# A change to a kernel

A Trainium2 kernel in Tile for eight cores. Each change is traced through the code before it is run; then its result is given, and at the end why.

## The inputs

From the reference program:

~~~python
D_MODEL = 1024
BATCH = 1
SEQ = 1024
DEPTH = 1
MIX_WIDTH = D_MODEL
HG_WIDTH = MIX_WIDTH // 2
HG_HEAD_DIM = 128
HG_HEADS = HG_WIDTH // HG_HEAD_DIM
GL_WIDTH = MIX_WIDTH - HG_WIDTH
GL_HEADS = 4
GL_DV = GL_WIDTH // GL_HEADS
GL_DK = GL_DV // 2
GL_QK = GL_HEADS * GL_DK
GATE_RANK = 16
GATE_TAU = 16.0
CHUNK = 16
N_GROUPS = 8
EXPERTS_PER_GROUP = 8
N_EXPERTS = N_GROUPS * EXPERTS_PER_GROUP
TOP_K = 2
D_EXPERT = D_MODEL // 2
MOE_BLOCK = 128
DEEPNORM_ALPHA = (2.0 * DEPTH) ** 0.25
DEEPNORM_BETA = (8.0 * DEPTH) ** -0.25
LN_EPS = 1e-5
IN_SPLITS = (HG_WIDTH, HG_WIDTH, HG_WIDTH, HG_WIDTH, GL_QK, GL_QK, GL_WIDTH, GATE_RANK, GL_WIDTH)
IN_COLS = sum(IN_SPLITS)
kernel_name = 'hymba_hgrn2_gla_hmoe_deepnorm'
_drawn_inputs = setup_float32
def setup_float32(seed: int = 0) -> dict:
    key = jax.random.key(0)
    ks = jax.random.split(key, 20)
    L = DEPTH
    f32 = jnp.float32
    def nrm(k, shape, scale):
        return jax.random.normal(k, shape, f32) * scale
    col_scale = jnp.concatenate([jnp.full((n,), DEEPNORM_BETA if i in (2, 6) else 1.0, f32)
                                 for i, n in enumerate(IN_SPLITS)])
    return {
        'x': nrm(ks[0], (BATCH, SEQ, D_MODEL), 1.0),
        'w_in': nrm(ks[1], (L, D_MODEL, IN_COLS), D_MODEL ** -0.5) * col_scale,
        'w_a2': nrm(ks[2], (L, GATE_RANK, GL_QK), GATE_RANK ** -0.5),
        'b_a': nrm(ks[3], (L, GL_QK), 0.1),
        'lb_logits': nrm(ks[4], (L + 1, HG_WIDTH), 0.5),
        'norm_h': 1.0 + nrm(ks[5], (L, HG_WIDTH), 0.02),
        'norm_g': 1.0 + nrm(ks[6], (L, GL_WIDTH), 0.02),
        'w_out': nrm(ks[7], (L, MIX_WIDTH, D_MODEL), MIX_WIDTH ** -0.5 * DEEPNORM_BETA),
        'ln1_g': 1.0 + nrm(ks[8], (L, D_MODEL), 0.02),
        'ln1_b': nrm(ks[9], (L, D_MODEL), 0.02),
        'w_group_router': nrm(ks[10], (L, D_MODEL, N_GROUPS), D_MODEL ** -0.5),
        'w_expert_router': nrm(ks[11], (L, D_MODEL, N_EXPERTS), D_MODEL ** -0.5),
        'w_gate': nrm(ks[12], (L, N_EXPERTS, D_MODEL, D_EXPERT), D_MODEL ** -0.5 * DEEPNORM_BETA),
        'w_up': nrm(ks[13], (L, N_EXPERTS, D_MODEL, D_EXPERT), D_MODEL ** -0.5 * DEEPNORM_BETA),
        'w_down': nrm(ks[14], (L, N_EXPERTS, D_EXPERT, D_MODEL), D_EXPERT ** -0.5 * DEEPNORM_BETA),
        'ln2_g': 1.0 + nrm(ks[15], (L, D_MODEL), 0.02),
        'ln2_b': nrm(ks[16], (L, D_MODEL), 0.02),
    }
def setup_float32(seed=0):
    import zlib
    import numpy as np
    out = dict(_drawn_inputs(seed))
    spreads = {}
    factors = {'w_a2': 2.684,
     'b_a': 6.441,
     'norm_h': 8.0,
     'norm_g': 8.0,
     'ln1_g': 2.947,
     'ln1_b': 2.803,
     'ln2_g': 2.863,
     'ln2_b': 2.858}
    for name, (base, spread) in spreads.items():
        noise = np.random.default_rng([zlib.crc32(name.encode()), seed]).standard_normal(out[name].shape)
        drawn = base * np.exp(spread * noise) if base else spread * noise
        out[name] = __import__('jax').numpy.asarray(drawn.astype(out[name].dtype))
    for name, factor in factors.items():
        out[name] = (out[name] * factor).astype(out[name].dtype)
    return out
def setup_inputs():
    return {k: jnp.asarray(v).astype(jnp.bfloat16) for k, v in setup_float32(0).items()}
~~~

## The kernel

This version passes the check below. Parts that the changes do not touch are left out, as marked.

~~~python
import numpy as np
import concourse.bass as bass
from concourse import mybir
from concourse.replica_groups import get_dma_mask_from_physical, logical_to_physical_core_id
from concourse.libnrt import PhysicalAddress
AXES = ("core_a", "core_b", "hbm")
NC = 8
T, D = 1024, 1024
CE = 64
NB = 2
CAP = 16 * NB
ALPHA = 2.0 ** 0.25
EPS = 1e-5
NMETA = 16
ROW = D + NMETA
BF = mybir.dt.bfloat16
F32 = mybir.dt.float32
I32 = mybir.dt.int32
U32 = mybir.dt.uint32
U8 = mybir.dt.uint8
ALU = mybir.AluOpType
ACT = mybir.ActivationFunctionType
AX = mybir.AxisListType
GROUPS = [list(range(NC))]
def input_shard_spec():
    return {
        "w_gate": (None, AXES, None, None),
        "w_up": (None, AXES, None, None),
        "w_down": (None, AXES, None, None),
    }
def _const_table():
    cols = {}
    parts = []
    def add(name, a):
        a = np.asarray(a, np.float32)
        cols[name] = (sum(p.shape[1] for p in parts), a.shape[1])
        parts.append(a)
# ... lines 38 to 41 left out
    add("io8", np.tile(np.arange(8), (128, 1)))
    add("io32m", np.tile(np.arange(CAP) - 256, (128, 1)))
    add("ioCm", np.tile(np.arange(CE) - 256, (128, 1)))
    add("gsub", np.tile(np.repeat(np.arange(8), 8), (128, 1)))
# ... lines 46 to 61 left out
def kernel(tc, ins, outs):
# ... lines 63 to 66 left out
    sp = nc.sync
    V, A, G, PE = nc.vector, nc.scalar, nc.gpsimd, nc.tensor
# ... lines 69 to 71 left out
    with ExitStack() as es:
        kp = es.enter_context(tc.sbuf_pool(name="keep", bufs=1))
        wp = es.enter_context(tc.sbuf_pool(name="wts", bufs=1))
        ct = kp.tile([128, ctab.shape[1]], BF, name="ct")
        core = kp.tile([128, 8], F32, name="core")
        def C(name):
            o, n = cc[name]
            return ct[:, o:o + n]
        def core_col(i):
            return core[:, i:i + 1]
        xa = wp.tile([128, 8, 1024], BF, name="xa", tag="xa")
        w4 = wp.tile([128, 8, 512], BF, name="w4", tag="w4")
        wga = kp.tile([128, 8, 16], BF, name="wga")
        xr = x2.rearrange("(b p) d -> p b d", p=128)
        sp.dma_start(out=ct[:], in_=consts[:, :])
        sp.dma_start(out=xa[:, 0:2, :], in_=xr[:, 0:2, :])
        pid = nc.sync.partition_id()
        g = pid // 4
# ... lines 90 to 92 left out
        def off(e, lo, hi):
            return nc.s_assert_within(sp.snap(e), lo, hi, skip_runtime_bounds_check_because="a fixed function of the core index, which lies in range(8)")
        off_f = off(512 + hh * 128 + g * 1792 + m * 64, 0, 2560)
        off_q = off(hh * 128 + g * 2048 + m * 64, 0, 2304)
        wr = lambda o, n: w_in[:, bass.ds(o, n)].rearrange("(k p) c -> p k c", p=128)
        sp.dma_start(out=w4[:, :, 128:256], in_=wr(off_f, 128))
        sp.dma_start(out=xa[:, 2:4, :], in_=xr[:, 2:4, :])
        sp.dma_start(out=wga[:], in_=w_in[:, 3072:3088].rearrange("(k p) c -> p k c", p=128))
        pid_sp = off(pid * 1, 0, 7)
        sp.dma_start(out=core[:], in_=cores[bass.ds(pid_sp, 1), :, :].rearrange("o p c -> (o p) c"))
        sp.dma_start(out=w4[:, :, 0:128], in_=wr(off_q, 128))
        sp.dma_start(out=xa[:, 4:6, :], in_=xr[:, 4:6, :])
        off_a = off(h4 * 64, 0, 192)
        off_h = off(h4 * 128, 0, 384)
        a2r = kp.tile([128, 64], BF, name="a2r")
        V.memset(a2r[:], 0.0)
        sp.dma_start(out=a2r[64:80, :], in_=ins["w_a2"][0, :, bass.ds(off_a, 64)])
        bar = kp.tile([128, 1], BF, name="bar")
        V.memset(bar[:], 0.0)
        sp.dma_start(out=bar[0:64, :], in_=ins["b_a"][0, bass.ds(off_a, 64)].rearrange("(p o) -> p o", o=1))
        lbr = kp.tile([128, 2], BF, name="lbr")
        sp.dma_start(out=lbr[:], in_=ins["lb_logits"][:, bass.ds(off_h, 128)].rearrange("l p -> p l"))
        sp.dma_start(out=xa[:, 6:8, :], in_=xr[:, 6:8, :])
        off_v = off(1024 + h4 * 128 + g * 1536, 0, 3088)
        off_g = off(1536 + h4 * 128 + g * 1552, 0, 3472)
        sp.dma_start(out=w4[:, :, 256:384], in_=wr(off_v, 128))
        sp.dma_start(out=w4[:, :, 384:512], in_=wr(off_g, 128))
        gnr = kp.tile([128, 2], BF, name="gnr")
        sp.dma_start(out=gnr[:, 0:1], in_=ins["norm_h"][0, bass.ds(off_h, 128)].rearrange("(p o) -> p o", o=1))
        sp.dma_start(out=gnr[:, 1:2], in_=ins["norm_g"][0, bass.ds(off_h, 128)].rearrange("(p o) -> p o", o=1))
        off_t = off(pid * 128, 0, 896)
        wrg = kp.tile([128, 8, 8], BF, name="wrg")
        wre = kp.tile([128, 8, 64], BF, name="wre")
        xm = kp.tile([128, 1024], BF, name="xm")
        lnp = kp.tile([128, 2, 8], BF, name="lnp")
        lnr = kp.tile([4, 1024], BF, name="lnr")
        SLOT = [("A0", "B0"), ("A1", "B1"), ("A2", "B2"), ("xa", "w4"), ("A3", "B3"), ("xT", "B5"), ("A0", "B0"), ("A1", "B1")]
        wts = []
        chain = []
        def wdma(out, in_):
            i = sp.dma_start(out=out, in_=in_)
            if len(chain) >= 4:
                tc.add_manual_dep(i.ins, chain[-4].ins.name,
                                  mybir.DependencyInfo(mybir.DependencyClass.Sync, mybir.DependencyReason.DATA),
                                  reason="weight stream depth")
            chain.append(i)
        def load_expert(e, pool=None, poolA=None):
            ta, tb = SLOT[e]
            wgu = (poolA or pool or wp).tile([128, 2, 8, 512], BF, name=f"wgu{e}", tag=ta)
            wd = (pool or wp).tile([128, 4, 1024], BF, name=f"wd{e}", tag=tb)
            for j, n in enumerate(("w_gate", "w_up")):
                for k in range(0, 8, 2):
                    wdma(wgu[:, j, k:k + 2], ins[n][0, e].rearrange("(p k) f -> p k f", p=128)[:, k:k + 2])
            for k in range(4):
                wdma(wd[:, k], ins["w_down"][0, e, k * 128:(k + 1) * 128, :])
            wts.append((wgu, wd))
        load_expert(0)
        sp.dma_start(out=xm[:], in_=x2[bass.ds(off_t, 128), :])
        sp.dma_start(out=wrg[:], in_=ins["w_group_router"][0].rearrange("(p k) c -> p k c", p=128))
        sp.dma_start(out=wre[:], in_=ins["w_expert_router"][0].rearrange("(p k) c -> p k c", p=128))
        for i, n in enumerate(("ln1_g", "ln1_b")):
            sp.dma_start(out=lnp[:, i, :], in_=ins[n][0, :].rearrange("(p k) -> p k", p=128))
        for i, n in enumerate(("ln1_g", "ln1_b", "ln2_g", "ln2_b")):
            sp.dma_start(out=lnr[i:i + 1, :], in_=ins[n][:, :])
        onesb = kp.tile([128, 128], BF, name="onesb")
        V.memset(onesb[:], 1.0)
        rsel = kp.tile([4, 4, 128], BF, name="rsel")
        V.tensor_copy(rsel[:], C("ident")[0:4, 0:4].unsqueeze(2).to_broadcast([4, 4, 128]))
        zer = kp.tile([128, 128], BF, name="zer")
        V.memset(zer[:], 0.0)
        eps = kp.tile([128, 1], F32, name="eps")
        V.memset(eps[:], EPS)
        onesf = kp.tile([128, 128], F32, name="onesf")
        G.memset(onesf[:], 1.0 / D)
        identb, trib = C("ident"), C("tri")
        identf = kp.tile([128, 128], F32, name="identf")
        G.tensor_copy(identf[:], identb)
        warm = kp.tile([128, 1], F32, name="warm")
        A.preload_act_table_set("natural_log_exp_and_others")
        caus = kp.tile([128, 128], U8, name="caus")
        G.tensor_copy(caus[:], C("causal"))
        glam = kp.tile([128, 8, 16], U8, name="glam")
        V.tensor_copy(glam[:], core_col(4).unsqueeze(2).to_broadcast([128, 8, 16]))
        a2 = kp.tile([128, 128], BF, name="a2")
        V.memset(a2[:], 0.0)
        V.tensor_scalar(a2[:, 0:64], a2r[:], core_col(4), None, ALU.mult)
        bcol = kp.tile([128, 1], F32, name="bcol")
        V.tensor_scalar(bcol[:], bar[:], core_col(4), None, ALU.mult)
        lbd = kp.tile([128, 8], F32, name="lbd")
        V.tensor_tensor(lbd[:, 0:1], lbr[:, 1:2], lbr[:, 0:1], ALU.subtract)
# ... lines 183 to 185 left out
        V.reciprocal(lbd[:, 1:2], lbd[:, 1:2])
        V.tensor_tensor(lbd[:, 2:3], lbd[:, 1:2], core_col(0), ALU.mult)
        V.tensor_tensor(lbd[:, 3:4], core_col(0), lbd[:, 2:3], ALU.subtract)
        V.tensor_scalar(lbd[:, 4:5], lbd[:, 3:4], 1e-18, None, ALU.max)
        A.activation(lbd[:, 5:6], lbd[:, 4:5], ACT.Ln)
        Ahg, Bhg, lnB = lbd[:, 2:3], lbd[:, 3:4], lbd[:, 5:6]
        gain = kp.tile([128, 2], F32, name="gain")
        oT = kp.tile([128, 8, 128], BF, name="oT")
        orx = kp.tile([128, 8, 128], BF, name="orx")
        xT = wp.tile([128, 8, 1024], BF, name="xT", tag="xT")
        with tc.sbuf_pool(name="mix", bufs=1) as mp, tc.psum_pool(name="psA", bufs=1) as pA:
            def H4(name, tag=None, bufs=1, shape=(128, 512), dt=F32):
                return mp.tile(list(shape), dt, name=name, tag=tag or name, bufs=bufs)
            def H2(name, tag=None, bufs=1, shape=(128, 4, 128)):
                return mp.tile(list(shape), BF, name=name, tag=tag or name, bufs=bufs)
            bm = H2("bm")
            G.memset(bm[:], 1.0)
            G.memset(bm[:, :, 0:1], 0.0)
            wup = pA.tile([128, 512], F32, name="wup", tag="pm", bufs=3)
            for i in range(22):
                PE.matmul(wup[:, 0:128], lhsT=zer[:], rhs=onesb[:], start=True, stop=True)
            def pj(name):
                return pA.tile([128, 512], F32, name=name, tag="pj", bufs=3)
            def proj(lo, ts, name):
                p = pj(name)
                for k in range(8):
                    PE.matmul(p[:], lhsT=w4[:, k, lo:lo + 128], rhs=xT[:, k, ts], start=(k == 0), stop=(k == 7))
                return p
            st = [dict() for _ in range(2)]
            def transposes(h):
                for b in range(4 * h, 4 * h + 4):
                    pt = pA.tile([128, 8, 128], BF, name="pt", tag="pt", bufs=2)
                    for k in range(8):
                        PE.transpose(pt[:, k, :], xa[:, b, k * 128:(k + 1) * 128], identb)
                    (V.tensor_copy if b % 2 == 0 else A.copy)(xT[:, :, b * 128:(b + 1) * 128], pt[:])
            def qk(h):
                ts = slice(h * 512, h * 512 + 512)
                s = st[h]
                if h == 0:
                    V.copy_predicated(w4[:, :, 192:208], glam[:], wga[:])
                p1 = proj(128, ts, "p1")
                pgb = H2("pgb", shape=(128, 512))
                A.copy(pgb[:], p1[:])
                p2 = pj("p2")
                PE.matmul(p2[:], lhsT=a2[:], rhs=pgb[:], start=True, stop=True)
                p2s = H4("p2s")
                A.activation(p2s[:], p2[:], ACT.Identity, bias=bcol[:])
                s["kpv"] = H4("kpv", bufs=2)
                A.activation(s["kpv"][:], p1[:], ACT.Identity, scale=core_col(1), bias=Bhg)
                z = H4("z", bufs=2)
                V.scalar_tensor_tensor(z[:], p1[:], core_col(0), p2s[:], ALU.mult, ALU.add)
                s["z"] = z
            def qproj(h):
                s = st[h]
                pq = proj(0, slice(h * 512, h * 512 + 512), "pq")
                s["q"] = H4("q", bufs=2)
                A.activation(s["q"][:], pq[:], ACT.Identity, scale=core_col(2))
            def gates(h):
                s = st[h]
                z = s["z"]
                zm = H4("zm")
                V.tensor_scalar(zm[:], z[:], -40.0, None, ALU.max)
                ee = H4("ee")
                A.activation(ee[:], zm[:], ACT.Exp, scale=-1.0)
                l2 = H4("l2")
                A.activation(l2[:], ee[:], ACT.Ln, bias=1.0)
                l1 = H4("l1")
                A.activation(l1[:], ee[:], ACT.Ln, bias=1.0, scale=Ahg)
                sg = H4("sg")
                A.activation(sg[:], l2[:], ACT.Exp, scale=-1.0, bias=lnB)
                V.scalar_tensor_tensor(l2[:], z[:], core_col(6), l2[:], ALU.mult, ALU.max)
                V.tensor_tensor(l1[:], l1[:], l2[:], ALU.subtract)
                kk = s["kpv"]
                (G if h == 0 else V).tensor_tensor(kk[:], kk[:], sg[:], ALU.subtract)
                s["kk"] = kk
                bb = H4("bb", bufs=2, shape=(128, 4, 128))
                V.tensor_tensor_scan(bb[:].rearrange("p n c -> p (n c)"), bm[:].rearrange("p n c -> p (n c)"), l1[:], 0.0, ALU.mult, ALU.add)
                s["bb"] = bb
            def vproj(h):
                s = st[h]
                pv = pA.tile([128, 4, 128], F32, name="pv", tag="pj", bufs=3)
                for n in range(4):
                    b = 4 * h + n
                    for k in range(8):
                        PE.matmul(pv[:, n, :], lhsT=xT[:, k, b * 128:(b + 1) * 128], rhs=w4[:, k, 256:384], start=(k == 0), stop=(k == 7))
                v = H2("v", bufs=2)
                A.copy(v[:], pv[:])
                s["v"] = v
            def gproj(h):
                s = st[h]
                pg = proj(384, slice(h * 512, h * 512 + 512), "pg")
                gc = H4("gc", bufs=2)
                V.tensor_scalar(gc[:], pg[:], -40.0, None, ALU.max)
                ge = H4("ge")
                A.activation(ge[:], gc[:], ACT.Exp, scale=-1.0)
                A.activation(ge[:], ge[:], ACT.Ln, bias=1.0)
                A.activation(ge[:], ge[:], ACT.Exp, scale=-1.0)
                G.tensor_tensor(gc[:], gc[:], ge[:], ALU.mult)
                s["gT"] = gc
            def prep(h):
                s = st[h]
                bb = s["bb"]
                b4 = bb[:].rearrange("p n (i c) -> p n i c", c=16)
                mid = b4[:, :, :, 7]
                bE = bb[:].rearrange("p n (i c) -> p n i c", c=32)[:, :, :, 31]
                t0 = H4("t0", shape=(128, 4, 8, 16))
                V.tensor_tensor(t0[:], b4, mid.unsqueeze(3).to_broadcast([128, 4, 8, 16]), ALU.subtract)
                t0f = t0[:].rearrange("p n i c -> p (n i c)")
                tb = H4("tb", shape=(128, 4, 32), bufs=2)
                mp_ = mid.rearrange("p n (g e) -> p n g e", e=2)
                G.tensor_tensor(tb[:, :, 0:4], mp_[:, :, :, 1], mp_[:, :, :, 0], ALU.subtract)
                G.tensor_tensor(tb[:, :, 4:12].rearrange("p n (g e) -> p n g e", e=2), bE.unsqueeze(3).to_broadcast([128, 4, 4, 2]), mp_, ALU.subtract)
                G.tensor_copy(tb[:, :, 12:14], mid[:, :, 0:2])
                G.tensor_tensor(tb[:, :, 14:20].rearrange("p n (g e) -> p n g e", e=2), mp_[:, :, 1:4], bE[:, :, 0:3].unsqueeze(3).to_broadcast([128, 4, 3, 2]), ALU.subtract)
                G.tensor_tensor(tb[:, :, 29:30], bE[:, :, 1:2], bE[:, :, 0:1], ALU.subtract)
                G.tensor_tensor(tb[:, :, 30:32], bE[:, :, 2:3].to_broadcast([128, 4, 2]), bE[:, :, 0:2], ALU.subtract)
                G.tensor_tensor(tb[:, :, 20:24], bE[:, :, 3:4].to_broadcast([128, 4, 4]), bE, ALU.subtract)
                G.memset(tb[:, :, 24:25], 0.0)
                G.tensor_copy(tb[:, :, 25:29], bE)
                ek = H4("ek")
                A.activation(ek[:], t0f, ACT.Exp, scale=core_col(5))
                A.activation(tb[:], tb[:], ACT.Exp, scale=core_col(3))
                eq = H4("eq")
                A.activation(eq[:], t0f, ACT.Exp, scale=core_col(3))
                s["tb"] = tb
                eo = lambda t: t.rearrange("p (n g e c) -> p n g e c", n=4, g=4, e=2)
                ng = lambda t: t.rearrange("p n g c -> p (n g) c")
                kte = H2("kte", bufs=2, shape=(128, 4, 4, 16))
                kw = H2("kw", bufs=2, shape=(128, 4, 4, 2, 16))
                kg = H2("kg", bufs=2, shape=(128, 4, 4, 2, 16))
                bc = lambda t, n: t.unsqueeze(3).to_broadcast([128, 4, t.shape[2], n])
                V.tensor_tensor(kte[:], eo(ek[:])[:, :, :, 0], eo(s["kk"][:])[:, :, :, 0], ALU.mult)
                V.tensor_tensor(kw[:, :, :, 1], eo(ek[:])[:, :, :, 1], eo(s["kk"][:])[:, :, :, 1], ALU.mult)
                qh = H2("qh", bufs=2)
                (G if h == 0 else V).tensor_tensor(qh[:].rearrange("p n c -> p (n c)"), eq[:], s["q"][:], ALU.mult)
                tk = tb[:, :, 4:12].rearrange("p n (g e) -> p n g e", e=2)
                V.tensor_tensor(kw[:, :, :, 0], kte[:], bc(tb[:, :, 0:4], 16), ALU.mult)
                V.tensor_tensor(kg[:, :, :, 0], kte[:], bc(tk[:, :, :, 0], 16), ALU.mult)
                V.tensor_tensor(kg[:, :, :, 1], kw[:, :, :, 1], bc(tk[:, :, :, 1], 16), ALU.mult)
                kgf = kg[:].rearrange("p n g e c -> p n g (e c)")
                kx = H2("kx", bufs=2, shape=(128, 4, 3, 32))
                V.tensor_tensor(kx[:, :, 1:3], kgf[:, :, 0:2], bc(tb[:, :, 30:32], 32), ALU.mult)
                V.tensor_tensor(kx[:, :, 0:1], kgf[:, :, 0:1], bc(tb[:, :, 29:30], 32), ALU.mult)
                qg = H2("qg", bufs=2)
                G.tensor_tensor(qg[:].rearrange("p n (i c) -> p n i c", c=16), qh[:].rearrange("p n (i c) -> p n i c", c=16), bc(tb[:, :, 12:20], 16), ALU.mult)
                ke = H2("ke", bufs=2)
                G.tensor_tensor(ke[:].rearrange("p n (i c) -> p n i c", c=32), kgf, bc(tb[:, :, 20:24], 32), ALU.mult)
                qe = H2("qe", bufs=2)
                G.tensor_tensor(qe[:].rearrange("p n (i c) -> p n i c", c=32), qg[:].rearrange("p n (i c) -> p n i c", c=32), bc(tb[:, :, 24:28], 32), ALU.mult)
                s.update(qe=qe, ke=ke, qg=qg, qh=qh, kte=kte, kw=kw, kgf=kgf, kx=kx)
            def scores(h):
                s = st[h]
                scT = H2("scT", bufs=2)
                G.memset(scT[:], 0.0)
                psc = pA.tile([128, 4, 128], F32, name="psc", tag="pm", bufs=3)
                PE.matmul(psc[:].rearrange("p a b -> p (a b)"), lhsT=zer[:], rhs=bm[:].rearrange("p n c -> p (n c)"), start=True, stop=False, skip_group_check=True)
                cf = lambda t: t.rearrange("p e c -> p (e c)")
                def mm(r0, n, c0, lhsT, rhs):
                    PE.matmul(psc[r0:r0 + lhsT.shape[1], n, c0:c0 + rhs.shape[1]], lhsT=lhsT, rhs=rhs, start=False, stop=True, skip_group_check=True)
                qh, qg, kgf, kx = s["qh"], s["qg"], s["kgf"], s["kx"]
                for n in range(4):
                    for i in range(4):
                        mm(32 * i, n, 32 * i, s["kte"][:, n, i], qh[:, n, 32 * i:32 * i + 16])
                        mm(32 * i, n, 32 * i + 16, cf(s["kw"][:, n, i]), qh[:, n, 32 * i + 16:32 * i + 32])
                for n in range(4):
                    mm(0, n, 32, kgf[:, n, 0], qg[:, n, 32:64])
                    mm(32, n, 64, kgf[:, n, 1], qg[:, n, 64:96])
                    mm(64, n, 96, kgf[:, n, 2], qg[:, n, 96:128])
                    mm(0, n, 64, kx[:, n, 0], qg[:, n, 64:96])
                    mm(0, n, 96, cf(kx[:, n, 1:3]), qg[:, n, 96:128])
                V.copy_predicated(scT[:], caus[:].unsqueeze(1).to_broadcast([128, 4, 128]), psc[:])
                s["scT"] = scT
            def state(h):
                s = st[h]
                pk = pA.tile([128, 4, 128], BF, name="pk", tag="pt", bufs=2)
                for n in range(4):
                    PE.transpose(pk[:, n, :], s["ke"][:, n, :], identb)
                kT = H2("kT")
                A.copy(kT[:], pk[:])
                pu = pA.tile([128, 4, 128], F32, name="pu", tag="pm", bufs=3)
                for n in range(4):
                    PE.matmul(pu[:, n, :], lhsT=kT[:, n, :], rhs=s["v"][:, n, :], start=True, stop=True)
                s["pu"] = pu
                s["S"] = []
                for n in range(4):
                    if h == 1 and n == 3:
                        break
                    Sn = mp.tile([128, 128], F32, name="S", tag="S", bufs=3)
                    if h == 0 and n == 0:
                        V.tensor_copy(Sn[:], pu[:, n, :])
                    else:
                        V.scalar_tensor_tensor(Sn[:], Sst[0][:], s["tb"][:, n, 28:29], pu[:, n, :], ALU.mult, ALU.add)
                    Sb = mp.tile([128, 128], BF, name="Sb", tag="Sb", bufs=8)
                    A.copy(Sb[:], Sn[:])
                    Sst[0] = Sn
                    Sbs.append(Sb)
            Sbs = [None]
            Sst = [None, None]
            def output(h):
                s = st[h]
                po = pA.tile([128, 4, 128], F32, name="po", tag="pj", bufs=3)
                for n in range(4):
                    Sb = Sbs[4 * h + n]
                    PE.matmul(po[:, n, :], lhsT=s["v"][:, n, :], rhs=s["scT"][:, n, :], start=True, stop=Sb is None)
                    if Sb is not None:
                        PE.matmul(po[:, n, :], lhsT=Sb[:], rhs=s["qe"][:, n, :], start=False, stop=True)
                sq = H2("sq", shape=(128, 512))
                pof = po[:].rearrange("p n c -> p (n c)")
                A.activation(sq[:], pof, ACT.Square)
                pss = pA.tile([128, 512], F32, name="pss", tag="pm", bufs=3)
                PE.matmul(pss[:], lhsT=onesb[:], rhs=sq[:], start=True, stop=True)
                og = H4("og")
                V.tensor_tensor(og[:], pof, s["gT"][:], ALU.mult)
                rr = H4("rr")
                A.activation(rr[:], pss[:], ACT.Ln, scale=1.0 / 128, bias=eps[:])
                A.activation(rr[:], rr[:], ACT.Exp, scale=-0.5)
                V.scalar_tensor_tensor(oT[:, 4 * h:4 * h + 4, :].rearrange("p n c -> p (n c)"), og[:], gain[:, 1:2], rr[:], ALU.mult, ALU.mult)
            transposes(0)
            qk(0)
            transposes(1)
            gates(0)
            qk(1)
            qproj(0)
            prep(0)
            gates(1)
            qproj(1)
            vproj(0)
            V.tensor_scalar(gain[:, 0:1], gnr[:, 1:2], core_col(4), None, ALU.mult)
            V.scalar_tensor_tensor(gain[:, 1:2], gnr[:, 0:1], core_col(0), gain[:, 0:1], ALU.mult, ALU.add)
            wrf = kp.tile([128, 8, 72], F32, name="wrf")
            wrb = mp.tile([128, 8, 72], F32, name="wrb")
            lnpf = kp.tile([128, 2, 8], F32, name="lnpf")
            G.tensor_copy(lnpf[:], lnp[:])
            G.tensor_tensor(wrf[:, :, 0:8], wrg[:], lnpf[:, 0, :].unsqueeze(2).to_broadcast([128, 8, 8]), ALU.mult)
            G.tensor_tensor(wrf[:, :, 8:72], wre[:], lnpf[:, 0, :].unsqueeze(2).to_broadcast([128, 8, 64]), ALU.mult)
            G.tensor_tensor(wrb[:, :, 0:8], wrg[:], lnpf[:, 1, :].unsqueeze(2).to_broadcast([128, 8, 8]), ALU.mult)
            G.tensor_tensor(wrb[:, :, 8:72], wre[:], lnpf[:, 1, :].unsqueeze(2).to_broadcast([128, 8, 64]), ALU.mult)
            def router_prep():
                pcs = pA.tile([128, 2, 72], F32, name="pcs", tag="pm", bufs=3)
                for j, w in enumerate((wrf, wrb)):
                    for k in range(8):
                        PE.matmul(pcs[:, j, :], lhsT=onesf[:], rhs=w[:, k, :], start=(k == 0), stop=(k == 7))
                lcst = kp.tile([128, 72], F32, name="lcst")
                A.activation(lcst[:], pcs[:, 1, :], ACT.Copy, scale=float(D))
                wcm = kp.tile([128, 72], F32, name="wcm")
                A.copy(wcm[:], pcs[:, 0, :])
                G.tensor_tensor(wrf[:], wrf[:], wcm[:].unsqueeze(1).to_broadcast([128, 8, 72]), ALU.subtract)
                idh = kp.tile([128, 2, 128], BF, name="idh")
                a_hi = 1.1875
                G.tensor_scalar(idh[:, 0, :], C("ident"), a_hi, None, ALU.mult)
                G.tensor_scalar(idh[:, 1, :], C("ident"), ALPHA - a_hi, None, ALU.mult)
                return lcst, idh
            scores(0)
            state(0)
            gproj(0)
            vproj(1)
            prep(1)
            output(0)
            scores(1)
            state(1)
            gproj(1)
            output(1)
            lcst, idh = router_prep()
        wout = wp.tile([128, 8, 1024], BF, name="wout", tag="xT")
        load_expert(1)
        load_expert(2)
        sp.dma_start(out=wout[:], in_=ins["w_out"][0].rearrange("(k p) d -> p k d", p=128))
        load_expert(3)
        rp = es.enter_context(tc.sbuf_pool(name="post", bufs=1))
        load_expert(4, rp)
        def table_after(name, inst):
            p = A.preload_act_table_set(name)
            tc.add_manual_dep(p.ins, inst.ins.name, mybir.DependencyInfo(mybir.DependencyClass.Sync, mybir.DependencyReason.DATA),
                              reason="table set order")
        def keep_warm(pool, tag, lhsT, rhs, n):
            f = pool.tile([128, 512], F32, name="kw", tag=tag, bufs=2 if tag == "pgu" else 1)
            for _ in range(n):
                PE.matmul(f[:], lhsT=lhsT, rhs=rhs, start=True, stop=True)
        with tc.collective(replica_groups=GROUPS, shared_outs=[orx[:]], sems=1) as co:
            inc = co.remote_dma_broadcast_einops(orx[:], oT[:], remote_sem=co.sems[0], rearrange="R P S F -> S P R F")
            co.wait_inc(co.sems[0], inc, acquire=[orx[:]])
        T_ = lambda name, shape, dt=F32, **k: rp.tile(list(shape), dt, name=name, **k)
        def ln_stats(src, pfx):
            sx = T_(pfx + "st", (128, 2, 6))
            for i in range(2):
                V.bn_stats(sx[:, i, :], src(i))
            mv = T_(pfx + "mv", (128, 2))
            V.bn_aggr(mv[:], sx[:].rearrange("p a b -> p (a b)"))
            rs = T_(pfx + "rs", (128, 1))
            A.activation(rs[:], mv[:, 1:2], ACT.Ln, bias=eps[:])
            A.activation(rs[:], rs[:], ACT.Exp, scale=-0.5)
            return mv, rs
        zz = T_("zz", (128, 1024))
        xh = T_("xh", (128, ROW), BF)
        PT = T_("PT", (128, NB, 128), BF)
        xs = T_("xs", (128, NB, ROW), BF)
        xg = T_("xg", (128, NB, ROW), BF)
        P = T_("P", (128, NB, 8, 16), BF)
        with tc.psum_pool(name="psD", bufs=1) as pD:
            ph = [pD.tile([128, 512], F32, name=f"ph{hf}") for hf in range(2)]
            lnb = T_("lnb", (128, 3, 1024), BF)
            x1a = T_("x1a", (128, 1024))
            for i in range(4):
                for hf in range(2):
                    c5 = slice(hf * 512, hf * 512 + 512)
                    pl = pD.tile([128, 512], F32, name="pl", tag=f"px{hf}")
                    PE.matmul(pl[:], lhsT=rsel[:, i, :], rhs=lnr[:, c5], start=True, stop=True)
                    if i == 1:
                        A.activation(x1a[:, c5], pl[:], ACT.Copy, scale=ALPHA)
                    else:
                        (A.copy if i else V.tensor_copy)(lnb[:, (0, 0, 1, 2)[i], c5], pl[:])
            for hf in range(2):
                for j in range(2):
                    PE.matmul(ph[hf][:], lhsT=idh[:, j, :], rhs=xm[:, hf * 512:hf * 512 + 512], start=(j == 0), stop=False)
            for hf in range(2):
                for k in range(8):
                    PE.matmul(ph[hf][:], lhsT=orx[:, k, :], rhs=wout[:, k, hf * 512:hf * 512 + 512], start=False, stop=(k == 7))
                A.copy(zz[:, hf * 512:hf * 512 + 512], ph[hf][:])
            mv, rs = ln_stats(lambda i: ph[i][:], "l1")
            x1T = T_("x1T", (128, 8, 128))
            zk = zz[:].rearrange("p (d k) -> p k d", k=8)
            for hf in range(2):
                px = pD.tile([128, 4, 128], F32, name=f"px{hf}", tag=f"px{hf}")
                for k in range(4):
                    PE.transpose(px[:, k, :], zk[:, hf * 4 + k, :], identf[:])
                if hf == 0:
                    V.tensor_copy(x1T[:, 0:4, :], px[:])
                else:
                    A.copy(x1T[:, 4:8, :], px[:])
            pr = pD.tile([128, 72], F32, name="pr", tag="pr")
            for k in range(8):
                PE.matmul(pr[:], lhsT=x1T[:, k, :], rhs=wrf[:, k, :], start=(k == 0), stop=(k == 7))
            nmr = T_("nmr", (128, 1))
            V.scalar_tensor_tensor(nmr[:], mv[:, 0:1], -1.0, rs[:], ALU.mult, ALU.mult)
# ... lines 520 to 531 left out
            pp = pD.tile([128, 8], F32, name="pp", tag="pr")
# ... lines 533 to 569 left out
            for b in range(NB):
                lt = P[:, b, :, :].rearrange("p s i -> p (s i)")
                for hf in range(2):
                    px2 = pD.tile([128, 512], F32, name="px2", tag=f"ph{hf}")
                    PE.matmul(px2[:], lhsT=lt, rhs=xh[:, hf * 512:hf * 512 + 512], start=True, stop=True)
                    if hf == 0 or b == 0:
                        A.copy(xs[:, b, hf * 512:hf * 512 + 512], px2[:])
                    else:
                        V.tensor_copy(xs[:, b, 512:1024], px2[:])
                pmt = pD.tile([128, NMETA], F32, name="pmt", tag="pmt")
                PE.matmul(pmt[:], lhsT=lt, rhs=xh[:, 1024:ROW], start=True, stop=True)
                V.tensor_copy(xs[:, b, 1024:ROW], pmt[:])
            for b in range(NB):
                ptp = pD.tile([128, 128], BF, name="ptp", tag="ptp")
                PE.transpose(ptp[:], P[:, b, :, :].rearrange("p s i -> p (s i)"), identb)
                last = A.copy(PT[:, b, :], ptp[:])
        table_after("silu_and_others", last)
        load_expert(5, rp, wp)
        with tc.collective(replica_groups=GROUPS, shared_outs=[xg[:]], sems=1) as co:
            inc = co.remote_dma_broadcast_einops(xg[:], xs[:], remote_sem=co.sems[0], rearrange="R (S a) b c -> S (R a) b c")
            co.wait_inc(co.sems[0], inc, acquire=[xg[:]])
        Pe = T_("Pe", (128, NB, 8, CE), BF)
        Pw = Pe
        NS = 8 * CE
        xeT = T_("xeT", (128, 8, NS), BF)
        Q = T_("Q", (128, 4, NB, 128), BF)
        xgk = xg[:, :, 0:1024].rearrange("p b (d k) -> p b k d", k=8)
        ysend = T_("ysend", (128, NB, 1024), BF, tag="x1T")
        with tc.psum_pool(name="psG", bufs=1) as pG, tc.sbuf_pool(name="mo", bufs=2) as op:
            keep_warm(pG, "pgu", identb, xs[:, NB - 1, 512:1024], 6)
            pps = pG.tile([128, NB, 8], F32, name="pps", tag="py", bufs=2)
            for b in range(NB):
                PE.matmul(pps[:, b, :], lhsT=trib, rhs=xg[:, b, 1024:1032], start=True, stop=(b == 0))
                for b2 in range(b):
                    PE.matmul(pps[:, b, :], lhsT=onesb[:], rhs=xg[:, b2, 1024:1032], start=False, stop=(b2 == b - 1))
            pmb = T_("pmb", (128, NB, 8))
            V.scalar_tensor_tensor(pmb[:], xg[:, :, 1024:1032], -256.0, pps[:], ALU.mult, ALU.add)
            for eh in range(2):
                for b in range(NB):
                    V.tensor_tensor(Pe[:, b, 4 * eh:4 * eh + 4], C("ioCm").unsqueeze(1).to_broadcast([128, 4, CE]),
                                    pmb[:, b, 4 * eh:4 * eh + 4].unsqueeze(2).to_broadcast([128, 4, CE]), ALU.is_equal)
            for eh in range(2):
                cs = slice(eh * NS // 2, (eh + 1) * NS // 2)
                for k in range(8):
                    pxe = pG.tile([128, NS // 2], F32, name="pxe", tag=f"c{k % 4}")
                    for b in range(NB):
                        PE.matmul(pxe[:], lhsT=xgk[:, b, k, :], rhs=Pe[:, b, 4 * eh:4 * eh + 4].rearrange("p e c -> p (e c)"),
                                  start=(b == 0), stop=(b == NB - 1))
                    if k % 2 == 0:
                        V.tensor_scalar(xeT[:, k, cs], pxe[:], lnpf[:, 0, k:k + 1], lnpf[:, 1, k:k + 1], ALU.mult, ALU.add)
                    else:
                        A.activation(xeT[:, k, cs], pxe[:], ACT.Identity, scale=lnpf[:, 0, k:k + 1], bias=lnpf[:, 1, k:k + 1])
            for b in range(NB):
                G.tensor_tensor(Pw[:, b], Pe[:, b], xg[:, b, 1032:1040].unsqueeze(2).to_broadcast([128, 8, CE]), ALU.mult)
            pcmb = [[pG.tile([128, 512], F32, name=f"pc{b}{hf}", tag=f"c{2 * b + hf}") for hf in range(2)] for b in range(NB)]
            hTs = {}
            ycopy = []
            yy = T_("yy", (128, 2, 1024), BF, tag="xg")
            def up(e):
                wgu = wts[e][0]
                es_ = slice(e * CE, e * CE + CE)
                pgu = pG.tile([128, 2, 4, CE], F32, name="pgu", tag="pgu", bufs=2)
                for j in range(2):
                    for fm in range(4):
                        for k in range(8):
                            PE.matmul(pgu[:, j, fm, :], lhsT=wgu[:, j, k, fm * 128:(fm + 1) * 128], rhs=xeT[:, k, es_],
                                      start=(k == 0), stop=(k == 7))
                sl = op.tile([128, 4, CE], F32, name="sl")
                i = A.activation(sl[:], pgu[:, 0], ACT.Silu)
                if e == 7:
                    table_after("natural_log_exp_and_others", i)
                hT = op.tile([128, 4, CE], BF, name="hT", bufs=3)
                V.tensor_tensor(hT[:], sl[:], pgu[:, 1], ALU.mult)
                hTs[e] = hT
            def down(p):
                y = yy[:, p % 2]
                for hf in range(2):
                    c5 = slice(hf * 512, hf * 512 + 512)
                    py = pG.tile([128, 512], F32, name="py", tag="py", bufs=2)
                    order = [(fm, e) for fm in range(4) for e in range(2)] if p < 3 else [(fm, e) for e in range(2) for fm in range(4)]
                    for fm, e in order:
                        PE.matmul(py[e * CE:e * CE + CE, :], lhsT=hTs[2 * p + e][:, fm, :], rhs=wts[2 * p + e][1][:, fm, c5],
                                  start=(fm == 0), stop=(fm == 3), skip_group_check=True)
                    ycopy.append((V.tensor_copy if hf == 0 else A.copy)(y[:, c5], py[:]))
                return y
            def combine(p, y):
                for hf in range(2):
                    for b in range(NB):
                        PE.matmul(pcmb[b][hf][:], lhsT=Q[:, p, b, :], rhs=y[:, hf * 512:hf * 512 + 512],
                                  start=(p == 0), stop=(p == 3))
            up(0)
            for b in range(NB):
                pq2 = pG.tile([128, 4, 128], BF, name="pq2", tag="py", bufs=2)
                for pr_ in range(4):
                    PE.transpose(pq2[:, pr_, :], Pw[:, b, 2 * pr_:2 * pr_ + 2, :].rearrange("p e c -> p (e c)"), identb)
                A.copy(Q[:, :, b, :], pq2[:])
            load_expert(6)
            up(1)
            for p in range(4):
                if p < 3:
                    up(2 * p + 2)
                y = down(p)
                if p == 0:
                    load_expert(7)
                    ar = op.tile([128, 1], F32, name="ar", bufs=1)
                    V.tensor_scalar(ar[:], rs[:], ALPHA, None, ALU.mult)
                    i0 = V.scalar_tensor_tensor(zz[:], zz[:], mv[:, 0:1], lnb[:, 0, :], ALU.subtract, ALU.mult)
                    V.scalar_tensor_tensor(x1a[:], zz[:], ar[:], x1a[:], ALU.mult, ALU.add)
                    tc.add_manual_dep(i0.ins, ycopy[0].ins.name, mybir.DependencyInfo(mybir.DependencyClass.Sync, mybir.DependencyReason.DATA),
                                      reason="residual in the slack of the expert phase")
                if p < 3:
                    up(2 * p + 3)
                combine(p, y)
            for hf in range(2):
                for b in range(NB):
                    (V.tensor_copy if b == 0 else A.copy)(ysend[:, b, hf * 512:hf * 512 + 512], pcmb[b][hf][:])
        yrx = T_("yrx", (128, NB, 1024), BF, tag="xs")
        with tc.collective(replica_groups=GROUPS, shared_outs=[yrx[:]], sems=1) as co:
            inc = co.remote_dma_broadcast_einops(yrx[:], ysend[:], remote_sem=co.sems[0], rearrange="R (S a) b c -> S (R a) b c")
# ... lines 689 to 691 left out
        with tc.psum_pool(name="psH", bufs=1) as pH:
            keep_warm(pH, "kw", identb, ysend[:, NB - 1, 512:1024], 7)
            for hf in range(2):
                c5 = slice(hf * 512, hf * 512 + 512)
                pz = pH.tile([128, 512], F32, name=f"pz{hf}")
# ... lines 697 to 702 left out
        oall = wp.tile([128, 8, 1024], BF, name="oall", tag="xa")
# ... lines 704 to 721 left out
~~~

## The check

Each version is built for the chip and then run in the instruction-level simulator with its race detector on. The run must end, and the outputs must be finite and agree with the reference within bounds. A version can fail by a data race, a semaphore race, a deadlock, NaN or inf, wrong values, a read of memory that it has not written, or a refusal by the build. The simulator fills memory that was never written with NaN and refuses most reads of bytes that still belong to an earlier tile. Tile gives a tile its slot at its first write; tiles of one tag take their slots in the order in which the code first writes them, while other ready work may be reordered; a deadlock over slots is found when the kernel is built.

## Change 1, to the kernel above

~~~diff
--- before.py
+++ after.py
@@ -95,12 +95,11 @@
         off_f = off(512 + hh * 128 + g * 1792 + m * 64, 0, 2560)
         off_q = off(hh * 128 + g * 2048 + m * 64, 0, 2304)
         wr = lambda o, n: w_in[:, bass.ds(o, n)].rearrange("(k p) c -> p k c", p=128)
-        sp.dma_start(out=w4[:, :, 128:256], in_=wr(off_f, 128))
         sp.dma_start(out=xa[:, 2:4, :], in_=xr[:, 2:4, :])
         sp.dma_start(out=wga[:], in_=w_in[:, 3072:3088].rearrange("(k p) c -> p k c", p=128))
+        sp.dma_start(out=w4[:, :, 128:256], in_=wr(off_f, 128))
         pid_sp = off(pid * 1, 0, 7)
         sp.dma_start(out=core[:], in_=cores[bass.ds(pid_sp, 1), :, :].rearrange("o p c -> (o p) c"))
-        sp.dma_start(out=w4[:, :, 0:128], in_=wr(off_q, 128))
         sp.dma_start(out=xa[:, 4:6, :], in_=xr[:, 4:6, :])
         off_a = off(h4 * 64, 0, 192)
         off_h = off(h4 * 128, 0, 384)
@@ -113,6 +112,7 @@
         lbr = kp.tile([128, 2], BF, name="lbr")
         sp.dma_start(out=lbr[:], in_=ins["lb_logits"][:, bass.ds(off_h, 128)].rearrange("l p -> p l"))
         sp.dma_start(out=xa[:, 6:8, :], in_=xr[:, 6:8, :])
+        sp.dma_start(out=w4[:, :, 0:128], in_=wr(off_q, 128))
         off_v = off(1024 + h4 * 128 + g * 1536, 0, 3088)
         off_g = off(1536 + h4 * 128 + g * 1552, 0, 3472)
         sp.dma_start(out=w4[:, :, 256:384], in_=wr(off_v, 128))
@@ -121,8 +121,6 @@
         sp.dma_start(out=gnr[:, 0:1], in_=ins["norm_h"][0, bass.ds(off_h, 128)].rearrange("(p o) -> p o", o=1))
         sp.dma_start(out=gnr[:, 1:2], in_=ins["norm_g"][0, bass.ds(off_h, 128)].rearrange("(p o) -> p o", o=1))
         off_t = off(pid * 128, 0, 896)
-        wrg = kp.tile([128, 8, 8], BF, name="wrg")
-        wre = kp.tile([128, 8, 64], BF, name="wre")
         xm = kp.tile([128, 1024], BF, name="xm")
         lnp = kp.tile([128, 2, 8], BF, name="lnp")
         lnr = kp.tile([4, 1024], BF, name="lnr")
@@ -148,8 +146,6 @@
             wts.append((wgu, wd))
         load_expert(0)
         sp.dma_start(out=xm[:], in_=x2[bass.ds(off_t, 128), :])
-        sp.dma_start(out=wrg[:], in_=ins["w_group_router"][0].rearrange("(p k) c -> p k c", p=128))
-        sp.dma_start(out=wre[:], in_=ins["w_expert_router"][0].rearrange("(p k) c -> p k c", p=128))
         for i, n in enumerate(("ln1_g", "ln1_b")):
             sp.dma_start(out=lnp[:, i, :], in_=ins[n][0, :].rearrange("(p k) -> p k", p=128))
         for i, n in enumerate(("ln1_g", "ln1_b", "ln2_g", "ln2_b")):
@@ -162,8 +158,6 @@
         V.memset(zer[:], 0.0)
         eps = kp.tile([128, 1], F32, name="eps")
         V.memset(eps[:], EPS)
-        onesf = kp.tile([128, 128], F32, name="onesf")
-        G.memset(onesf[:], 1.0 / D)
         identb, trib = C("ident"), C("tri")
         identf = kp.tile([128, 128], F32, name="identf")
         G.tensor_copy(identf[:], identb)
@@ -198,6 +192,10 @@
                 return mp.tile(list(shape), dt, name=name, tag=tag or name, bufs=bufs)
             def H2(name, tag=None, bufs=1, shape=(128, 4, 128)):
                 return mp.tile(list(shape), BF, name=name, tag=tag or name, bufs=bufs)
+            wrg = mp.tile([128, 8, 8], BF, name="wrg")
+            wre = mp.tile([128, 8, 64], BF, name="wre")
+            sp.dma_start(out=wrg[:], in_=ins["w_group_router"][0].rearrange("(p k) c -> p k c", p=128))
+            sp.dma_start(out=wre[:], in_=ins["w_expert_router"][0].rearrange("(p k) c -> p k c", p=128))
             bm = H2("bm")
             G.memset(bm[:], 1.0)
             G.memset(bm[:, :, 0:1], 0.0)
@@ -217,7 +215,7 @@
                     pt = pA.tile([128, 8, 128], BF, name="pt", tag="pt", bufs=2)
                     for k in range(8):
                         PE.transpose(pt[:, k, :], xa[:, b, k * 128:(k + 1) * 128], identb)
-                    (V.tensor_copy if b % 2 == 0 else A.copy)(xT[:, :, b * 128:(b + 1) * 128], pt[:])
+                    (V.tensor_copy if b % 2 == 0 or b == 7 else A.copy)(xT[:, :, b * 128:(b + 1) * 128], pt[:])
             def qk(h):
                 ts = slice(h * 512, h * 512 + 512)
                 s = st[h]
@@ -230,11 +228,11 @@
                 PE.matmul(p2[:], lhsT=a2[:], rhs=pgb[:], start=True, stop=True)
                 p2s = H4("p2s")
                 A.activation(p2s[:], p2[:], ACT.Identity, bias=bcol[:])
-                s["kpv"] = H4("kpv", bufs=2)
-                A.activation(s["kpv"][:], p1[:], ACT.Identity, scale=core_col(1), bias=Bhg)
                 z = H4("z", bufs=2)
                 V.scalar_tensor_tensor(z[:], p1[:], core_col(0), p2s[:], ALU.mult, ALU.add)
                 s["z"] = z
+                s["kpv"] = H4("kpv", bufs=2)
+                A.activation(s["kpv"][:], p1[:], ACT.Identity, scale=core_col(1), bias=Bhg)
             def qproj(h):
                 s = st[h]
                 pq = proj(0, slice(h * 512, h * 512 + 512), "pq")
@@ -405,46 +403,45 @@
             transposes(1)
             gates(0)
             qk(1)
+            gates(1)
             qproj(0)
+            qproj(1)
             prep(0)
-            gates(1)
-            qproj(1)
+            prep(1)
             vproj(0)
+            scores(0)
+            state(0)
+            vproj(1)
+            scores(1)
+            state(1)
+            gproj(0)
+            gproj(1)
+            output(0)
+            output(1)
             V.tensor_scalar(gain[:, 0:1], gnr[:, 1:2], core_col(4), None, ALU.mult)
             V.scalar_tensor_tensor(gain[:, 1:2], gnr[:, 0:1], core_col(0), gain[:, 0:1], ALU.mult, ALU.add)
             wrf = kp.tile([128, 8, 72], F32, name="wrf")
-            wrb = mp.tile([128, 8, 72], F32, name="wrb")
+            wrt = kp.tile([128, 8, 72], BF, name="wrt")
             lnpf = kp.tile([128, 2, 8], F32, name="lnpf")
             G.tensor_copy(lnpf[:], lnp[:])
-            G.tensor_tensor(wrf[:, :, 0:8], wrg[:], lnpf[:, 0, :].unsqueeze(2).to_broadcast([128, 8, 8]), ALU.mult)
-            G.tensor_tensor(wrf[:, :, 8:72], wre[:], lnpf[:, 0, :].unsqueeze(2).to_broadcast([128, 8, 64]), ALU.mult)
-            G.tensor_tensor(wrb[:, :, 0:8], wrg[:], lnpf[:, 1, :].unsqueeze(2).to_broadcast([128, 8, 8]), ALU.mult)
-            G.tensor_tensor(wrb[:, :, 8:72], wre[:], lnpf[:, 1, :].unsqueeze(2).to_broadcast([128, 8, 64]), ALU.mult)
+            G.tensor_copy(wrt[:, :, 0:8], wrg[:])
+            G.tensor_copy(wrt[:, :, 8:72], wre[:])
+            G.tensor_tensor(wrf[:], wrt[:], lnpf[:, 0, :].unsqueeze(2).to_broadcast([128, 8, 72]), ALU.mult)
             def router_prep():
                 pcs = pA.tile([128, 2, 72], F32, name="pcs", tag="pm", bufs=3)
-                for j, w in enumerate((wrf, wrb)):
+                for j in range(2):
                     for k in range(8):
-                        PE.matmul(pcs[:, j, :], lhsT=onesf[:], rhs=w[:, k, :], start=(k == 0), stop=(k == 7))
+                        PE.matmul(pcs[:, j, :], lhsT=lnp[:, j, k:k + 1].to_broadcast([128, 128]), rhs=wrt[:, k, :], start=(k == 0), stop=(k == 7))
                 lcst = kp.tile([128, 72], F32, name="lcst")
-                A.activation(lcst[:], pcs[:, 1, :], ACT.Copy, scale=float(D))
+                A.copy(lcst[:], pcs[:, 1, :])
                 wcm = kp.tile([128, 72], F32, name="wcm")
-                A.copy(wcm[:], pcs[:, 0, :])
+                A.activation(wcm[:], pcs[:, 0, :], ACT.Copy, scale=1.0 / D)
                 G.tensor_tensor(wrf[:], wrf[:], wcm[:].unsqueeze(1).to_broadcast([128, 8, 72]), ALU.subtract)
                 idh = kp.tile([128, 2, 128], BF, name="idh")
                 a_hi = 1.1875
                 G.tensor_scalar(idh[:, 0, :], C("ident"), a_hi, None, ALU.mult)
                 G.tensor_scalar(idh[:, 1, :], C("ident"), ALPHA - a_hi, None, ALU.mult)
                 return lcst, idh
-            scores(0)
-            state(0)
-            gproj(0)
-            vproj(1)
-            prep(1)
-            output(0)
-            scores(1)
-            state(1)
-            gproj(1)
-            output(1)
             lcst, idh = router_prep()
         wout = wp.tile([128, 8, 1024], BF, name="wout", tag="xT")
         load_expert(1)
@@ -483,17 +480,7 @@
         P = T_("P", (128, NB, 8, 16), BF)
         with tc.psum_pool(name="psD", bufs=1) as pD:
             ph = [pD.tile([128, 512], F32, name=f"ph{hf}") for hf in range(2)]
-            lnb = T_("lnb", (128, 3, 1024), BF)
-            x1a = T_("x1a", (128, 1024))
-            for i in range(4):
-                for hf in range(2):
-                    c5 = slice(hf * 512, hf * 512 + 512)
-                    pl = pD.tile([128, 512], F32, name="pl", tag=f"px{hf}")
-                    PE.matmul(pl[:], lhsT=rsel[:, i, :], rhs=lnr[:, c5], start=True, stop=True)
-                    if i == 1:
-                        A.activation(x1a[:, c5], pl[:], ACT.Copy, scale=ALPHA)
-                    else:
-                        (A.copy if i else V.tensor_copy)(lnb[:, (0, 0, 1, 2)[i], c5], pl[:])
+            keep_warm(pD, "kw", identb, oT[:, 4:8, :].rearrange("p n c -> p (n c)"), 6)
             for hf in range(2):
                 for j in range(2):
                     PE.matmul(ph[hf][:], lhsT=idh[:, j, :], rhs=xm[:, hf * 512:hf * 512 + 512], start=(j == 0), stop=False)
@@ -596,7 +583,17 @@
         xgk = xg[:, :, 0:1024].rearrange("p b (d k) -> p b k d", k=8)
         ysend = T_("ysend", (128, NB, 1024), BF, tag="x1T")
         with tc.psum_pool(name="psG", bufs=1) as pG, tc.sbuf_pool(name="mo", bufs=2) as op:
-            keep_warm(pG, "pgu", identb, xs[:, NB - 1, 512:1024], 6)
+            lnb = T_("lnb", (128, 3, 1024), BF)
+            x1a = T_("x1a", (128, 1024))
+            for i in range(4):
+                for hf in range(2):
+                    c5 = slice(hf * 512, hf * 512 + 512)
+                    pl = pG.tile([128, 512], F32, name="pl", tag=f"c{(2 * i + hf) % 4}")
+                    PE.matmul(pl[:], lhsT=rsel[:, i, :], rhs=lnr[:, c5], start=True, stop=True)
+                    if i == 1:
+                        A.activation(x1a[:, c5], pl[:], ACT.Copy, scale=ALPHA)
+                    else:
+                        (A.copy if hf else V.tensor_copy)(lnb[:, (0, 0, 1, 2)[i], c5], pl[:])
             pps = pG.tile([128, NB, 8], F32, name="pps", tag="py", bufs=2)
             for b in range(NB):
                 PE.matmul(pps[:, b, :], lhsT=trib, rhs=xg[:, b, 1024:1032], start=True, stop=(b == 0))
@@ -608,7 +605,7 @@
                 for b in range(NB):
                     V.tensor_tensor(Pe[:, b, 4 * eh:4 * eh + 4], C("ioCm").unsqueeze(1).to_broadcast([128, 4, CE]),
                                     pmb[:, b, 4 * eh:4 * eh + 4].unsqueeze(2).to_broadcast([128, 4, CE]), ALU.is_equal)
-            for eh in range(2):
+            def gather(eh):
                 cs = slice(eh * NS // 2, (eh + 1) * NS // 2)
                 for k in range(8):
                     pxe = pG.tile([128, NS // 2], F32, name="pxe", tag=f"c{k % 4}")
@@ -619,9 +616,6 @@
                         V.tensor_scalar(xeT[:, k, cs], pxe[:], lnpf[:, 0, k:k + 1], lnpf[:, 1, k:k + 1], ALU.mult, ALU.add)
                     else:
                         A.activation(xeT[:, k, cs], pxe[:], ACT.Identity, scale=lnpf[:, 0, k:k + 1], bias=lnpf[:, 1, k:k + 1])
-            for b in range(NB):
-                G.tensor_tensor(Pw[:, b], Pe[:, b], xg[:, b, 1032:1040].unsqueeze(2).to_broadcast([128, 8, CE]), ALU.mult)
-            pcmb = [[pG.tile([128, 512], F32, name=f"pc{b}{hf}", tag=f"c{2 * b + hf}") for hf in range(2)] for b in range(NB)]
             hTs = {}
             ycopy = []
             yy = T_("yy", (128, 2, 1024), BF, tag="xg")
@@ -657,7 +651,11 @@
                     for b in range(NB):
                         PE.matmul(pcmb[b][hf][:], lhsT=Q[:, p, b, :], rhs=y[:, hf * 512:hf * 512 + 512],
                                   start=(p == 0), stop=(p == 3))
+            gather(0)
             up(0)
+            gather(1)
+            for b in range(NB):
+                G.tensor_tensor(Pw[:, b], Pe[:, b], xg[:, b, 1032:1040].unsqueeze(2).to_broadcast([128, 8, CE]), ALU.mult)
             for b in range(NB):
                 pq2 = pG.tile([128, 4, 128], BF, name="pq2", tag="py", bufs=2)
                 for pr_ in range(4):
@@ -665,6 +663,7 @@
                 A.copy(Q[:, :, b, :], pq2[:])
             load_expert(6)
             up(1)
+            pcmb = [[pG.tile([128, 512], F32, name=f"pc{b}{hf}", tag=f"c{2 * b + hf}") for hf in range(2)] for b in range(NB)]
             for p in range(4):
                 if p < 3:
                     up(2 * p + 2)
~~~

### Trace

1. The hunks in the diff's order.
 - Input DMAs: the `w4[:, :, 128:256]` and `w4[:, :, 0:128]` loads move later on the `sp` queue.
 - `wrg` and `wre` move from `kp` to `mp`, with their DMAs.
 - `onesf` and its memset go.
 - `transposes`: the copy for b == 7 moves to V.
 - `qk`: `z` is now coded before `kpv`.
 - The mixer call order changes. The `gain` lines keep their text, but the calls around them move. `wrb` is replaced by a bf16 `wrt`.
 - `router_prep`: `lhsT` becomes a broadcast of `lnp`, and the scales of `lcst` and `wcm` change.
 - psD: the `lnb`/`x1a` block leaves and `keep_warm(pD, "kw", ...)` enters.
 - psG: its `keep_warm` leaves and the `lnb`/`x1a` block enters on tags c0 to c3.
 - The expert gather becomes `gather(eh)`, interleaved with `up(0)`. The `Pw` multiply and `pcmb` come later.

2. Input DMAs. Does any reader of `w4` now precede its load? `proj(128, ...)` reads columns 128:256 and `copy_predicated` overwrites 192:208. Both are coded in `qk(0)`, after all four `w4` loads, and `qproj` reads 0:128 later still. The loads write disjoint columns, so Tile's RAW and WAW tracking orders each reader behind its own DMA.

3. `wrg`/`wre` in `mp`. They are written by two `sp` DMAs at the head of the mix pool and read by `G.tensor_copy(wrt[:, :, 0:8], wrg[:])` and its 8:72 partner. 8 + 64 = 72 columns, so `wrt` is full. In bytes per partition, `mp` loses `wrb` (8*72*4 = 2304) and gains 128 + 1024. `kp` loses 128 + 1024 + 512 and gains 1152. Both pools shrink.

4. PSUM and slot order in the mixer. Tag `pj` (3 slots) is first written in the order p1, p2, p1, p2, pq0, pq1, pv0, pv1, pg0, pg1, po0, po1. p2 of h = 1 is freed after its one reader, the `p2s` activation, pv1 after `A.copy(v[:], pv[:])` and pg0 after the `gc` max, all coded before po0. Tag `pm` runs wup, psc0, pu0, psc1, pu1, pss0, pss1, pcs. psc1 takes wup's slot, pu1 takes psc0's, and pss0 takes pu0's, which the `Sn` updates finish with. Every release depends on instructions coded earlier, so no cycle forms.

5. SBUF tags in the mixer. Both halves are now live together across `prep(0)`, `prep(1)`. `kpv`, `z`, `q`, `bb`, `v`, `tb`, `kte`, `kw`, `kg`, `kx`, `qh`, `qg`, `ke`, `qe`, `scT` and `gc` each have `bufs=2` and two tiles. Single-buffer ones such as `zm`, `ee`, `l1`, `l2`, `sg`, `t0`, `ek`, `eq`, `ge` and `kT` are read only inside the call that writes them. `Sb` has 8 buffers for 4 + 3 = 7 tiles. `Sbs` then has 8 entries, so `Sbs[4 * h + n]` is in range for h = 1, n = 3. `z` before `kpv` only reorders two readers of `p1`.

6. Who writes what `output` reads? Its last line is `V.scalar_tensor_tensor(oT[...], og[:], gain[:, 1:2], rr[:], ALU.mult, ALU.mult)`. `scT`, `v`, `qe`, `gT` and `Sb` are all written by earlier calls: `scores(0)`, `state(0)`, `gproj(0)` and so on precede `output(0)`. `gain` is `kp.tile([128, 2], F32, name="gain")`, with no memset after it. Its printed writers are `V.tensor_scalar(gain[:, 0:1], gnr[:, 1:2], ...)` and `V.scalar_tensor_tensor(gain[:, 1:2], gnr[:, 0:1], ...)`. In the old file these stood after `vproj(0)` and before `scores(0)`, with `output(0)` far below.

 In the new file the added calls `scores(0)` through `output(1)` sit between `vproj(0)` and the `gain` lines. Traced in code order: `output(0)` reads `gain[:, 1:2]`, `output(1)` reads it again, and only then are columns 0 and 1 written.

7. Could Tile put the writers first? Its dependencies come from access history in code order. The read in `output(0)` has no earlier write to depend on, and the later write becomes a WAR successor of that read. Scheduling therefore keeps the writer behind both reads. No printed line writes `gain` under another name, and the omitted lines of this region (183 to 185) precede its `kp.tile` call. The tile also gets its slot only at its first write, coded after both reads. So the read meets bytes that were never written, on every schedule. If the build let it through, the bytes would be NaN fill or another tile's.

8. `router_prep`. The new `lhsT` is `lnp[:, j, k:k + 1].to_broadcast([128, 128])`, bf16 with step 0, against bf16 `wrt[:, k, :]`. The sum over p and k gives the sum of g*w for j = 0 and of b*w for j = 1. Formerly `onesf` carried 1/D and `lcst` multiplied by D; now `wcm` carries 1/D. The values agree. The Trainium skill's tensor engine page gives the fast weight load a column step range of -1,023 to 1,024, and 0 lies within it. The j = 1 group starts after j = 0 has ended, in other columns, so clearing the bank's bits loses no partial sum. No printed line still uses `onesf` or `wrb`.

9. psD. Known tags are ph0, ph1, px0, px1, pr, pmt, ptp: 7 banks, and `kw` makes 8, the per-partition count the Trainium skill's PSUM page gives. Lines 520 to 531 and 533 to 569 are left out and could hold another tag, so the count stays open there. `keep_warm` reads `oT[:, 4:8, :]`, 4 * 128 = 512 columns, written by `output(1)`. Its result is never read.

10. psG. Tags c0 to c3, two `py` and two `pgu` make 8 banks. `pl` uses c{(2i+hf) % 4}: i = 0 gives c0 and c1, i = 1 gives c2 and c3, i = 3 gives c2 and c3 again. Each is freed by its one copy. `pxe` follows on the same tags, then `pcmb` after `gather(1)`. `lnb` and `x1a` are next read in the p == 0 residual, after their writes.

11. The gather. `gather(0)` fills `xeT` columns 0 to 255, and `up(0)` reads 0 to 63. `gather(1)` fills the rest before `up(1)`. `Pw = Pe` is multiplied in place only after both gathers, so the one-hot values are still intact for them. `yy` shares tag `xg`; its first write is in `down(0)`, after the multiply's read of `xg[:, b, 1032:1040]`. `pcmb` is bound before `combine` first runs.

12. Weighing. The open bank count in step 9 is only possible; steps 2 to 5, 10 and 11 close. Step 6 is certain and lies early in the mixer. The forecast is that the version fails because `output(0)` reads `gain[:, 1:2]` before anything has written it. It should show as a read of an unwritten tile, with NaN in `oT` as the less likely first sign.

Verdict before the run: it reads memory that it has not written, or goes out of bounds (chance of passing: 3 in 100).

### Result

The version read memory that it had not written, or went out of bounds.

~~~text
concourse.bass_interp.WorkerFailure: Worker process crashed during simulation: 1 (exit code 1), 2 (exit code 1), 3 (exit code 1), 4 (exit code 1), 5 (exit code 1), 6 (exit code 1), 7 (exit code 1), 8 (exit code 1)
Worker 1 raised RuntimeError: Attempt to read data for sbuf tensor gain_184 (id: 30) accessed memory that's uninitialized
(The other workers' errors are in this exception's `raised`, and on stderr.)
~~~

## Trying a fix

Step 6 of the trace already found this fault. The message's `gain_184` (id: 30) is its `gain` tile, and "uninitialized" is the read of `gain[:, 1:2]` in `output(0)`. Both writers must be coded before that call; this placement leaves the new order of the mixer calls intact.

~~~diff
--- before.py
+++ after.py
@@ -417,8 +417,8 @@
             gproj(0)
             gproj(1)
+            V.tensor_scalar(gain[:, 0:1], gnr[:, 1:2], core_col(4), None, ALU.mult)
+            V.scalar_tensor_tensor(gain[:, 1:2], gnr[:, 0:1], core_col(0), gain[:, 0:1], ALU.mult, ALU.add)
             output(0)
             output(1)
-            V.tensor_scalar(gain[:, 0:1], gnr[:, 1:2], core_col(4), None, ALU.mult)
-            V.scalar_tensor_tensor(gain[:, 1:2], gnr[:, 0:1], core_col(0), gain[:, 0:1], ALU.mult, ALU.add)
             wrf = kp.tile([128, 8, 72], F32, name="wrf")
             wrt = kp.tile([128, 8, 72], BF, name="wrt")
~~~

Both columns of `gain` are now written before `output(0)`, from `gnr` and `core`, whose loads are coded far earlier, so Tile orders each read behind its write. No tile or bank is added. What the trace left open is a use of `onesf` or `lnb` in left-out lines, or a ninth PSUM bank in psD. The build reached simulation, so those would already have shown, and a pass is likely. Chance of passing: 88 in 100.

The patched version passed the check.

The run confirms the repair: with both `gain` lines above `output(0)`, the simulator check passes; the patched version was not run on a chip. The patch cures the fault and adds no more order than the data needs. It gives up no part of the change, since the new order of the mixer calls stays. The pass covers change 1 as a whole, so no hunk of it is proven alone. By the code, any place for the two lines after the `gain` tile call and before `output(0)` would serve as well, such as their old one before `scores(0)`; only the printed placement was run.

## Why change 1 failed

Tile derives its dependencies from the access history in code order. A read coded before every write of its tile has nothing to wait for, and the later write becomes a successor of the read.

In the kernel before the change, the two writers stood after `vproj(0)` and before `scores(0)`, and that order protected the reads. Change 1 coded `output(0)` and `output(1)` above those writers, so the first read of `gain[:, 1:2]` met bytes that nothing had written.

A chip would be harmed too: by the code, the scalar read would take whatever those bytes hold and scale all of `oT` with it, which `remote_dma_broadcast_einops(orx[:], oT[:], ...)` then sends to the cores. This is not run.

The trace in hindsight. The forecast was right. Step 6 decided it by setting the moved calls against the two `gain` writers; step 7 showed that scheduling could not rescue the read. Both hold. One remark is false: step 12 says that the fault of step 6 lies early in the mixer, but `output(0)` is the last but one of the moved calls, near the mixer's end. Recounted: `Sbs` holds 1 + 4 + 3 = 8 entries, `wrb` was 8*72*4 = 2304 bytes, and psG has four c tags, two `py` and two `pgu`, 8 banks. Step 9 left the psD bank count open because of left-out lines; the patched version keeps those psD lines and was built, so that doubt is settled. The build let the read through, as step 7 allowed for, and the simulator refused it; NaN in `oT`, step 12's less likely first sign, was not what the run showed.

To carry over. When a change reorders calls to helper functions in Tile code, list the tiles that each helper reads from the enclosing scope and check that the lines writing the parts that a call reads still come before that call.
